# A change to a kernel

A Trainium2 kernel in Tile. Each change is traced through the code before it is run; then its result is given, and at the end why.

## The inputs

From the reference program:

~~~python
D_MODEL = 1024
BATCH = 1
SEQ = 256
DEPTH = 2
N_MIXERS = 2
ATTN_HEADS = 16
ATTN_HEAD_DIM = D_MODEL // ATTN_HEADS
ROT_DIM = ATTN_HEAD_DIM // 4
ROPE_THETA = 500000.0
MOBA_BLOCK = 256
MOBA_TOPK = 3
Q_CHUNK = 64
MLSTM_HEADS = 8
MLSTM_QK_DIM = D_MODEL // (2 * MLSTM_HEADS)
MLSTM_V_DIM = D_MODEL // MLSTM_HEADS
MLSTM_CHUNK = 64
GATE_SOFTCAP = 15.0
MLSTM_IN_WIDTH = 2 * MLSTM_HEADS * MLSTM_QK_DIM + MLSTM_HEADS * MLSTM_V_DIM + D_MODEL + 2 * MLSTM_HEADS
D_FF = ((8 * D_MODEL + 3 * 256 - 1) // (3 * 256)) * 256
RMS_EPS = 1e-6
kernel_name = "hybrid_moba_mlstm_swiglu"
_drawn_inputs = setup_inputs
def setup_inputs(seed: int = 0) -> dict:
    key = jax.random.key(seed)
    ks = jax.random.split(key, 16)
    n_attn = (DEPTH + 1) // 2
    n_mlstm = DEPTH // 2
    out_scale = (2 * DEPTH) ** -0.5
    def dense(k, shape, fan_in, scale=1.0):
        return jax.random.normal(k, shape, jnp.float32) * (scale * fan_in ** -0.5)
    def gain(k, shape):
        return 1.0 + 0.02 * jax.random.normal(k, shape, jnp.float32)
    x = jax.random.normal(ks[0], (BATCH, SEQ, D_MODEL), jnp.float32)
    attn_norm = gain(ks[1], (n_attn, D_MODEL))
    attn_w_qkv = dense(ks[2], (n_attn, D_MODEL, 3 * D_MODEL), D_MODEL)
    attn_w_o = dense(ks[3], (n_attn, D_MODEL, D_MODEL), D_MODEL, out_scale)
    mlstm_norm = gain(ks[4], (n_mlstm, D_MODEL))
    mlstm_w_in = dense(ks[5], (n_mlstm, D_MODEL, MLSTM_IN_WIDTH), D_MODEL)
    i_bias = 0.1 * jax.random.normal(ks[6], (n_mlstm, MLSTM_HEADS), jnp.float32)
    f_bias = (jnp.linspace(3.0, 6.0, MLSTM_HEADS, dtype=jnp.float32)[None, :]
              + 0.1 * jax.random.normal(ks[7], (n_mlstm, MLSTM_HEADS), jnp.float32))
    mlstm_b_gates = jnp.concatenate([i_bias, f_bias], axis=-1)
    mlstm_head_norm = gain(ks[8], (n_mlstm, D_MODEL))
    mlstm_w_out = dense(ks[9], (n_mlstm, D_MODEL, D_MODEL), D_MODEL, out_scale)
    ffn_norm = gain(ks[10], (DEPTH, D_MODEL))
    ffn_w_gate_up = dense(ks[11], (DEPTH, D_MODEL, 2 * D_FF), D_MODEL)
    ffn_w_down = dense(ks[12], (DEPTH, D_FF, D_MODEL), D_FF, out_scale)
    final_norm = gain(ks[13], (D_MODEL,))
    return {"x": x, "attn_norm": attn_norm, "attn_w_qkv": attn_w_qkv, "attn_w_o": attn_w_o,
            "mlstm_norm": mlstm_norm, "mlstm_w_in": mlstm_w_in, "mlstm_b_gates": mlstm_b_gates,
            "mlstm_head_norm": mlstm_head_norm, "mlstm_w_out": mlstm_w_out,
            "ffn_norm": ffn_norm, "ffn_w_gate_up": ffn_w_gate_up, "ffn_w_down": ffn_w_down,
            "final_norm": final_norm}
def setup_inputs(seed=0):
    import zlib
    import numpy as np
    out = dict(_drawn_inputs(seed))
    spreads = {}
    factors = {'attn_norm': 8.0,
     'mlstm_norm': 4.339,
     'mlstm_head_norm': 8.0,
     'ffn_norm': 4.773,
     'final_norm': 2.739}
    for name, (base, spread) in spreads.items():
        noise = np.random.default_rng([zlib.crc32(name.encode()), seed]).standard_normal(out[name].shape)
        drawn = base * np.exp(spread * noise) if base else spread * noise
        out[name] = __import__('jax').numpy.asarray(drawn.astype(out[name].dtype))
    for name, factor in factors.items():
        out[name] = (out[name] * factor).astype(out[name].dtype)
    return out
~~~

## The kernel

This version passes the check below. Parts that the changes do not touch are left out, as marked.

~~~python
from contextlib import ExitStack
from heapq import heappop, heappush
from itertools import islice
import concourse.bass as bass
import concourse.tile as tile
from concourse import mybir
from concourse._compat import with_exitstack
F32 = mybir.dt.float32
F32R = mybir.dt.float32r
BF16 = mybir.dt.bfloat16
AF = mybir.ActivationFunctionType
ALU = mybir.AluOpType
PSUM = bass.MemoryType.PSUM
P = 128
S = 256
NF = 8
NJ = 22
EPS = 1e-6
LOOK = 4
A_LOOK = 4
ORDER = (0, 4, 5, 6, 1, 7, 1)
V1 = 4
WBUFS = 8
RAW = 4
LAG = 6
WARM = 16
A_D1, A_X, A_D2, A_N, A_D3, A_L, A_D4, A_O1, A_O2 = 0.5, 1, 3, 1, 1, 1.5, 0.5, 1, 1
A_O3, A_D5, A_D6, A_E, A_R, A_S, A_S2, A_W = 1, 2, 0, 1, 5, 6, 1.5, 1
A_START, A_STEP, A_T, A_V = 26, 3.0, 8, 14
M_START, M_STEP, M_A, M_B, M_C, M_G2, M_G3 = 32, 5, 1.5, 12, 22, 23, 28
C_COS, C_SIN, C_AMASK, C_ID = 0, 256, 512, 768
C_EMASK, C_TRIU, C_TRIS, C_ID2, C_END = 896, 1152, 1280, 1408, 1416
V_ATTN, V_FFN0, V_MLSTM, V_FFN1, V_HEAD, V_BIAS, V_END = 0, 8, 16, 24, 32, 40, 56
def unit_names():
    def each(name, ids):
        return [(name, i, h) for i in ids for h in range(2)]
    def outer(name):
        return [(name + "*", k, 0) for k in range(NF)]
    def a_units():
        n, v = [], each("av", range(4))
        parts = {0: [v[0:4]], 1: [v[4:4 + V1 // 4], v[4 + V1 // 4:]]}
        for i in ORDER:
            n += parts[i].pop(0) if i < 4 else each("aqk", [i])
        return n
    def ffn(l):
        n = outer(f"gu{l}")
        nd = 0
        for j in range(4, NJ):
            while nd <= j - LAG and j >= 6:
                n.append((f"d{l}", nd // 2, nd % 2))
                nd += 1
            n += each(f"gu{l}", [j])
        return n + [(f"d{l}", i // 2, i % 2) for i in range(nd, NJ)]
    n = outer("aqk") + a_units() + each("ao", range(4)) + ffn(0)
    n += outer("mqk") + each("mv", (0, 1)) + each("mo", (0, 1)) + each("mv", (2, 3)) + each("mo", (2, 3))
    n += each("mout", range(4)) + ffn(1)
    return n
@with_exitstack
def trunk_kernel(ctx: ExitStack, tc: tile.TileContext, x, w, wg, fw, tab, out):
# ... lines 60 to 62 left out
    const = ctx.enter_context(tc.tile_pool(name="const", bufs=1))
    pad_pool = ctx.enter_context(tc.tile_pool(name="pad", bufs=1))
    def pad(pool, n):
        t = pool.tile([P, n], F32, name=f"pad{len(pads)}", bufs=1)
        nc.gpsimd.memset(t[:, 0:1], 0.0)
        pads.append(t)
    pads = []
    pad(pad_pool, 56)
    raw_pool = ctx.enter_context(tc.tile_pool(name="raw", bufs=RAW))
    w_pool = ctx.enter_context(tc.tile_pool(name="wsplit", bufs=WBUFS))
    xp = ctx.enter_context(tc.tile_pool(name="xp", bufs=1))
    sm = ctx.enter_context(tc.tile_pool(name="small", bufs=2))
    ps_pool = ctx.enter_context(tc.tile_pool(name="ps", bufs=4, space=PSUM))
    acc_pool = ctx.enter_context(tc.tile_pool(name="acc", bufs=4, space=PSUM))
    ctx.enter_context(tc.manual_schedule(engines={mybir.EngineType.PE}))
    vector_scalar = {mybir.EngineType.DVE, mybir.EngineType.Activation}
    def ps_tile():
        return ps_pool.tile([P, 512], F32, name="ps", tag="ps")
    def acc_tile():
        return acc_pool.tile([P, 512], F32, name="acc", tag="acc")
    warm = const.tile([P, S], BF16, name="warm")
    nc.gpsimd.memset(warm, 0.0)
    wps = acc_tile()
    for _ in range(WARM):
        nc.tensor.matmul(wps[:, 0:S], lhsT=warm[:, 0:P], rhs=warm, start=True, stop=True)
    dummy = const.tile([P, 1], F32, name="dummy")
# ... lines 89 to 91 left out
    XV = xp.tile([P, V_END + NF * S], F32, name="XV")
    vt = XV[:, 0:V_END]
    X = XV[:, V_END:].rearrange("p (f t) -> p f t", f=NF)
    tab_t = const.tile([P, C_END], F32, name="tab_t")
    raws = []
    split = {}
    def pieces(c):
        return (slice(0, S), slice(S, 1024)) if c == 0 else (slice(0, 1024),)
    def load(upto):
        while len(raws) < min(upto, len(names)):
            c = len(raws)
            raw = raw_pool.tile([P, 1024], F32, name="raw", tag="raw")
# ... lines 104 to 113 left out
    def low(c, sl):
        wh, wl = split[c]
        nc.vector.tensor_sub(wl[:, sl], raws[c][:, sl], wh[:, sl].bitcast(F32))
    def prefetch(upto, lag=0):
        for c in range(len(split), min(upto, len(names))):
            load(c + RAW - 1)
            wh, wl = (w_pool.tile([P, 1024], F32R, name=a, tag=a) for a in ("wh", "wl"))
            split[c] = (wh, wl)
            cuts = (0, S, 512, 1024) if c == 0 else (0, 512, 1024) if c == 1 else (0, 1024)
            for sl in map(slice, cuts, cuts[1:]):
                nc.scalar.copy(wh[:, sl], raws[c][:, sl])
                lows.append((c, sl))
                if len(lows) > lag:
                    low(*lows.pop(0))
                if c < NF and sl.start == 0:
                    n0.feed(c)
        while len(lows) > lag:
            low(*lows.pop(0))
    wlag = [0]
    look = [LOOK]
    def unit(name, i, h):
        c = index[(name, i, h)]
        prefetch(c + 1 + look[0], wlag[0])
        return split[c]
# ... lines 138 to 141 left out
    meancol = const.tile([P, 1], F32, name="meancol")
    nc.gpsimd.memset(meancol, 1.0 / 1024.0)
    mhalf = const.tile([P, 2], F32, name="mhalf")
    nc.gpsimd.memset(mhalf, -0.5)
    def mm(o, lhsT, rhs, start, stop):
        nc.tensor.matmul(o, lhsT=lhsT, rhs=rhs, start=start, stop=stop, skip_group_check=True)
    def mm3(o, a, b, start, stop):
        mm(o, a[0], b[0], start, False)
        mm(o, a[0], b[1], False, False)
        mm(o, a[1], b[0], False, stop)
    class Norm:
        def __init__(self, col):
            self.col = col
            self.h = xp.tile([P, NF, S], F32R, name="xh", tag="xh")
            self.l = xp.tile([P, NF, S], F32R, name="xl", tag="xl")
            self.ssum = None
            self.order = ExitStack()
        def feed(self, f):
            wc = vt[:, self.col + f:self.col + f + 1]
            nc.scalar.activation(self.h[:, f], X[:, f], AF.Copy, scale=wc)
            nc.vector.scalar_tensor_tensor(out=self.l[:, f], in0=X[:, f], scalar=wc,
                                           in1=self.h[:, f].bitcast(F32), op0=ALU.mult, op1=ALU.subtract)
        def square(self, f):
            xs = X[:, f:f + 2].rearrange("p f t -> p (f t)")
            if self.ssum is None:
                self.ssum = sm.tile([P, 512], F32, name="ssum", tag="ssum", bufs=1)
                nc.scalar.activation(self.ssum, xs, AF.Square)
            else:
                sq = sm.tile([P, 512], F32, name="sq", tag="sq")
                nc.scalar.activation(sq, xs, AF.Square)
                nc.gpsimd.tensor_add(self.ssum, self.ssum, sq)
            if f == NF - 2:
                nc.gpsimd.tensor_add(self.ssum[:, 0:S], self.ssum[:, 0:S], self.ssum[:, S:512])
        def mean(self):
            ms = acc_tile()
            for t in range(2):
                mm(ms[:, t:t + 1], self.ssum[:, t * P:(t + 1) * P], meancol, True, True)
            self.r = sm.tile([P, 2], F32, name="r", tag="r")
            nc.vector.tensor_scalar(self.r, ms[:, 0:2], EPS, None, op0=ALU.add)
            nc.gpsimd.tensor_tensor(out=self.r, in0=self.r, in1=mhalf, op=ALU.pow)
        def rows(self):
            pb = acc_tile()
            for t in range(2):
                nc.tensor.transpose(pb[:, t * P:(t + 1) * P], self.r[:, t:t + 1].to_broadcast([P, P]), ident)
            self.R = sm.tile([P, S], F32, name="R", tag="R", bufs=1)
            nc.scalar.copy(self.R, pb[:, 0:S])
        def R2(self):
            return self.R.unsqueeze(1).to_broadcast([P, 2, S])
        def x(self, f):
            return (self.h[:, f], self.l[:, f])
        def xt(self, f, t):
            return (self.h[:, f, t * P:(t + 1) * P], self.l[:, f, t * P:(t + 1) * P])
    def pair_block(name, i, n, bank):
        for k in range(NF):
            if k % 4 == 0:
                u = unit(name, i, k // 4)
            for g in range(2):
                o = (k % 4) * S + g * P
                mm3(bank[:, g * S:(g + 1) * S], (u[0][:, o:o + P], u[1][:, o:o + P]), n.x(k),
                    k == 0 and g == 0, k == NF - 1)
            yield
    def first_block(name, n, hooks={}):
        banks = [ps_tile() for _ in range(4)]
        for k in range(NF):
            u = unit(name + "*", k, 0)
            for i in range(4):
                for g in range(2):
                    o = i * S + g * P
                    mm3(banks[i][:, g * S:(g + 1) * S], (u[0][:, o:o + P], u[1][:, o:o + P]), n.x(k),
                        k == 0 and g == 0, k == NF - 1)
            if k == 0:
                n.order.close()
                for f in range(0, NF, 2):
                    n.square(f)
            if k == (5 if n is n0 else 4):
                n.mean()
            if k == 6:
                n.rows()
            if k in hooks:
                hooks[k]()
        return banks
    def tok_block(name, i0, n, evict, later):
        banks = [acc_tile() for _ in range(2)]
        for k in range(NF):
            if k % 2 == 0:
                u = unit(name, i0 + k // 4, k // 2 % 2)
            for t in range(2):
                wh, wl = (a[:, (k % 2) * 512:(k % 2 + 1) * 512] for a in u)
                mm3(banks[t], n.xt(k, t), (wh, wl), k == 0, k == NF - 1)
                yield
        later(evict, i0 // 2, banks)
    class Stream:
        def __init__(self, *gens):
            self.gens = list(gens)
            self.pos = 0
            self.queue = []
            self.count = 0
        def at(self, pos, f, *args):
            heappush(self.queue, (pos, self.count, f, args))
            self.count += 1
        def later(self, d, f, *args):
            self.at(self.pos + d, f, *args)
        def when(self, pos, ready, f, *args):
            def attempt():
                if ready():
                    f(*args)
                else:
                    self.later(0.5, attempt)
            self.at(pos, attempt)
        def step(self):
            while self.gens:
                ready, gen = self.gens[0]
                if not ready():
                    return False
                self.gens[0] = (always, gen)
                if next(gen, self) is not self:
                    self.pos += 1
                    return True
                self.gens.pop(0)
            return False
        def run(self):
            while self.queue:
                if self.pos < self.queue[0][0] and self.step():
                    continue
                pos, _, f, args = heappop(self.queue)
                self.pos = max(self.pos, pos)
                f(*args)
            while self.step():
                pass
    def always():
        return True
    def out_tiles(acc, u, rhs, first, last, fs=range(NF)):
        for f in fs:
            o = f * P
            mm3(acc[f // 2][:, (f % 2) * S:(f % 2 + 1) * S], (u[0][:, o:o + P], u[1][:, o:o + P]), rhs,
                first and f % 2 == 0, last)
    def out_steps(acc, name, i, src):
        u, rhs = unit(name, i // 2, i % 2), src.pop(i)
        for b in range(4):
            out_tiles(acc, u, rhs, False, False, fs=(2 * b, 2 * b + 1))
            yield
    def out_start(acc, name, src):
        steps = []
        for bs in ((0, 1), (2, 3)):
            acc.extend(acc_tile() for _ in bs)
            for i in range(2):
                if bs[0] == 0:
                    steps.append((unit(name, 0, i), src.pop(i)))
                u, rhs = steps[i]
                for b in bs:
                    out_tiles(acc, u, rhs, i == 0, False, fs=(2 * b, 2 * b + 1))
                    yield
    def residual(acc, b):
        xs = X[:, 2 * b:2 * b + 2].rearrange("p f t -> p (f t)")
        nc.vector.tensor_add(xs, xs, acc[b])
# ... lines 297 to 309 left out
    def tok_tiles(acc, u, h, t, c, last):
        sl, cs = slice(t * P, (t + 1) * P), slice(c * 512, (c + 1) * 512)
        mm3(acc[2 * t + c], (h[0][:, sl], h[1][:, sl]), (u[0][:, cs], u[1][:, cs]), False, last)
    def finish_last(acc, steps, fwb, fp):
        for t in range(2):
            ss = sm.tile([P, 4], F32, name="ss", tag="fss")
            y = fp.tile([P, 1024], F32, name="yout", tag="yout")
            for c in range(2):
# ... lines 318 to 320 left out
                sq = fp.tile([P, 512], F32, name="fsq", tag="fsq")
# ... lines 322 to 327 left out
            for c in range(2):
# ... lines 329 to 334 left out
                nc.sync.dma_start(out=out[t * P:(t + 1) * P, cs], in_=y[:, cs])
    n = n0 = Norm(V_ATTN)
    prefetch(NF - 1)
    banks = first_block("aqk", n)
    gw = const.tile([P, NF, 16], F32, name="gw")
    nc.sync.dma_start(out=gw, in_=wg)
    gws = const.tile([P, NF, 32], F32R, name="gws")
    nc.scalar.copy(gws[:, :, 0:16], gw)
    nc.vector.tensor_sub(gws[:, :, 16:32], gw, gws[:, :, 0:16].bitcast(F32))
    emask = const.tile([P, S], BF16, name="emask")
    nc.gpsimd.tensor_copy(emask, tab_t[:, C_EMASK:C_EMASK + S])
    idb = const.tile([P, P], BF16, name="idb")
# ... lines 347 to 349 left out
    sel = const.tile([P, 8], F32R, name="sel")
    nc.gpsimd.tensor_copy(sel, tab_t[:, C_ID2:C_ID2 + 8])
    AR = const.tile([P, 384], F32R, name="AR")
    nc.gpsimd.memset(AR.bitcast(F32), 0.0)
    def stacks(pool, mv, bufs, ubufs=2, later=None):
        u = pool.tile([P, 1024], F32R, name="u", tag="u", bufs=ubufs)
        nc.scalar.copy(u[:, 0:512], mv)
        st = pool.tile([P, 2, 768], F32R, name="stk", tag="stk", bufs=bufs)
        def rest():
            nc.vector.tensor_sub(u[:, 512:1024], mv, u[:, 0:512].bitcast(F32))
            for hh in range(2):
                r = slice(hh * 64, hh * 64 + 64)
                nc.sync.dma_start(out=st[0:64, hh].bitcast(F32), in_=u[r, 0:768].bitcast(F32))
                nc.sync.dma_start(out=st[64:128, hh, 0:512].bitcast(F32), in_=u[r, 512:1024].bitcast(F32))
                nc.sync.dma_start(out=st[64:128, hh, 512:768].bitcast(F32), in_=u[r, 0:256].bitcast(F32))
        if later is None:
            rest()
        else:
            later(rest)
        return st
    def dots(o, T, a0, na, m0, nm):
        a = T[:, 256 + a0:256 + a0 + na]
        mm(o, a, T[:, m0:m0 + nm], True, False)
        mm(o, a, T[:, 512 + m0:512 + m0 + nm], False, True)
    with ExitStack() as actx:
        ap = actx.enter_context(tc.tile_pool(name="attn", bufs=3))
        ap1 = actx.enter_context(tc.tile_pool(name="attn1", bufs=1))
        Cr = ap1.tile([P, S], F32, name="Cr")
        Sr = ap1.tile([P, S], F32, name="Sr")
# ... lines 379 to 381 left out
        VT = ap1.tile([P, 2, 16, P], F32R, name="VT")
        swap = [8 + i if i < 8 else i - 8 if i < 16 else i for i in range(32)]
        st = {}
        def rotary(hp, bank):
            b3 = bank.rearrange("p (g t) -> p g t", g=2)
            qk = ap.tile([P, 512], F32, name="qk", tag="qk", bufs=2)
            sh = ap.tile([P, 512], F32, name="sh", tag="sh", bufs=2)
            qk3, sh3 = (a.rearrange("p (g t) -> p g t", g=2) for a in (qk, sh))
            nc.vector.stream_shuffle(sh, bank, swap)
            nc.vector.tensor_mul(qk3, b3, Cr.unsqueeze(1).to_broadcast([P, 2, S]))
            nc.gpsimd.tensor_mul(sh3, sh3, Sr.unsqueeze(1).to_broadcast([P, 2, S]))
            nc.gpsimd.tensor_add(qk, qk, sh)
            def stack():
                st[hp] = stacks(ap, qk, 3, later=lambda f: main.later(A_S2, lambda: (f(), stacked.add(hp))))
            main.later(A_S, stack)
        evicted = set()
        stacked = set()
        def v_evict(n0, banks, part=0):
            for t in range(2):
                dst = VT[:, t, n0 * 8:n0 * 8 + 8].rearrange("p (h two) d -> p h (two d)", two=2)
                hi = dst.rearrange("p h (c d) -> p h c d", d=64)[:, :, 0::3]
                src = banks[t].rearrange("p (h two d) -> p h two d", two=2, d=64)
                if part == 0:
                    nc.scalar.activation(hi, src, AF.Copy, scale=n.r[:, t:t + 1])
                    continue
                for o in range(2):
                    nc.vector.scalar_tensor_tensor(out=dst[:, :, 64 + o * 64:128 + o * 64], in0=src[:, :, o],
                                                   scalar=n.r[:, t:t + 1], in1=hi[:, :, o].bitcast(F32),
                                                   op0=ALU.mult, op1=ALU.subtract)
            if part == 0:
                main.later(A_E, v_evict, n0, banks, 1)
            else:
                evicted.add(n0)
        pr = {}
        def scores(h):
            T = st[h // 2][:, h % 2]
            sc = ps_tile()
            dots(sc[:, 0:P], T, 0, P, 0, P)
            dots(sc[:, P:384], T, P, P, 0, S)
            main.later(A_D1, softmax, h, sc)
        def softmax(h, sc):
            mx = sm.tile([P, 2], F32, name="mx", tag="mx", bufs=3)
            ss = sm.tile([P, 2], F32, name="ss", tag="ss", bufs=3)
            pt = ap.tile([P, 384], F32, name="p", tag="p", bufs=5)
            for t, sl, ms in ((1, slice(P, 384), slice(0, S)), (0, slice(0, P), slice(P, S))):
                nc.vector.tensor_tensor_reduce(out=pt[:, sl], in0=sc[:, sl], in1=amask[:, ms], scale=-0.125,
                                               scalar=3.0e38, op0=ALU.add, op1=ALU.min, accum_out=mx[:, t:t + 1])
            main.later(A_X, exps, h, pt, mx, ss)
        def exps(h, pt, mx, ss):
            for t, sl in ((1, slice(P, 384)), (0, slice(0, P))):
                nc.scalar.activation(pt[:, sl], pt[:, sl], AF.Exp, bias=mx[:, t:t + 1], scale=-1.0,
                                     accum_out=ss[:, t:t + 1])
            main.later(A_D2, recip, h, pt, ss)
        def recip(h, pt, ss):
            nc.vector.reciprocal(ss, ss)
            main.later(A_N, normalize, h, pt, ss)
        def normalize(h, pt, ss):
            for t, sl in ((0, slice(0, P)), (1, slice(P, 384))):
                nc.scalar.activation(pt[:, sl], pt[:, sl], AF.Copy, scale=ss[:, t:t + 1])
            pr[h] = pt
        pT = {}
        def transposes(h):
            pt = pr.pop(h)
            tp = ps_tile()
            for i in range(3):
                nc.tensor.transpose(tp[:, i * P:(i + 1) * P], pt[:, i * P:(i + 1) * P], ident)
            main.later(A_D3, halves, h, tp)
        def halves(h, tp):
            ph = ap.tile([P, 384], F32R, name="ph", tag="ph", bufs=3)
            pl = ap.tile([P, 384], F32R, name="pl", tag="pl", bufs=3)
            nc.scalar.copy(ph, tp[:, 0:384])
            main.later(A_L, lows_p, h, tp, ph, pl)
        def lows_p(h, tp, ph, pl):
            pT[h] = (ph, pl)
            nc.vector.tensor_sub(pl, tp[:, 0:384], ph.bitcast(F32))
        ot = {}
        pair = {}
        def values(h):
            hp, hh = h // 2, h % 2
            if hh == 0:
                pair[hp] = ps_tile()
            po = pair[hp]
            c = hh * S
            a = pT.pop(h)
            mm(po[:, c:c + S], VT[:, 0, h], a[0][:, 0:S], True, False)
            mm(po[:, c:c + S], VT[:, 0, h], a[1][:, 0:S], False, False)
            mm(po[:, c + P:c + S], VT[:, 1, h], a[0][:, S:384], False, False)
            mm(po[:, c + P:c + S], VT[:, 1, h], a[1][:, S:384], False, True)
            if hh == 0:
                return
            main.later(A_D4, heads_out, hp, po)
        def heads_out(hp, po):
            o = ap.tile([P, S], F32, name="o", tag="o", bufs=2)
            for hh in range(2):
                r, q = slice(hh * 64, hh * 64 + 64), slice(64 - hh * 64, 128 - hh * 64)
                nc.scalar.copy(o[r, :], po[q, hh * S:(hh + 1) * S])
            main.later(A_O1, out_sum, hp, po, o)
        def out_sum(hp, po, o):
            for hh in range(2):
                r = slice(hh * 64, hh * 64 + 64)
                nc.vector.tensor_add(o[r, :], po[r, hh * S:(hh + 1) * S], o[r, :])
            main.later(A_O2, out_split, hp, o)
        def out_split(hp, o):
            oh = ap.tile([P, S], F32R, name="oh", tag="oh", bufs=4)
            ol = ap.tile([P, S], F32R, name="ol", tag="ol", bufs=4)
            nc.scalar.copy(oh, o)
            main.later(A_O3, out_low, hp, o, oh, ol)
        def out_low(hp, o, oh, ol):
            nc.vector.tensor_sub(ol, o, oh.bitcast(F32))
            ot[hp] = (oh, ol)
        def qk(hp):
            b = ps_tile()
            yield from pair_block("aqk", hp, n, b)
            main.later(A_D5, rotary, hp, b)
        acc = []
        blocks = [tok_block("av", 2 * i, n, v_evict, lambda *a: main.later(A_D6, *a)) for i in range(2)]
        parts = {0: [blocks[0]], 1: [islice(blocks[1], V1), blocks[1]]}
        main = Stream(*[(always, parts[i].pop(0) if i < 4 else qk(i)) for i in ORDER],
                      ((lambda: 0 in ot and 1 in ot), out_start(acc, "ao", ot)), *[((lambda hp=hp: hp in ot), out_steps(acc, "ao", hp, ot)) for hp in range(2, 7)])
        for hp in range(4):
            main.at(A_R * hp, rotary, hp, banks[hp])
        for h in range(16):
            s0 = A_START + A_STEP * h
            main.when(s0, lambda h=h: h // 2 in stacked, scores, h)
            main.when(s0 + A_T, lambda h=h: h in pr, transposes, h)
            main.when(s0 + A_V, lambda h=h: h in pT and h // 8 in evicted, values, h)
        with tc.manual_schedule(engines=vector_scalar):
            wlag[0], look[0] = A_W, A_LOOK
            main.run()
            wlag[0], look[0] = 0, LOOK
            prefetch(len(split))
        n = finish(acc, [(unit("ao", 3, 1), ot.pop(7))], V_FFN0)
    def ffn(l, n, fp, col):
        hid = {}
        last_phase = col is None
        if last_phase:
            fwb = fp.tile([P, 1024], F32, name="fwb", bufs=1)
            nc.sync.dma_start(out=fwb, in_=fw)
        def post(j, bank):
            t = fp.tile([P, 512], F32, name="tgu", tag="tgu", bufs=2)
            nc.vector.tensor_mul(t.rearrange("p (g t) -> p g t", g=2), bank.rearrange("p (g t) -> p g t", g=2),
                                 n.R2())
            s = fp.tile([P, S], F32, name="sil", tag="sil", bufs=2)
            nc.scalar.activation(s, t[:, 0:S], AF.Silu)
            hd = fp.tile([P, S], F32, name="hd", tag="hd", bufs=2)
            nc.vector.tensor_mul(hd, s, t[:, S:512])
            hh = fp.tile([P, S], F32R, name="hh", tag="hh", bufs=7)
            hl = fp.tile([P, S], F32R, name="hl", tag="hl", bufs=7)
            nc.scalar.copy(hh, hd)
            nc.vector.tensor_sub(hl, hd, hh.bitcast(F32))
            hid[j] = (hh, hl)
        banks = first_block(f"gu{l}", n)
        for j in range(4):
            post(j, banks[j])
        acc = []
        def down(j):
            u = unit(f"d{l}", j // 2, j % 2)
            if not acc:
                acc.extend(acc_tile() for _ in range(4))
                if last_phase:
                    for b in range(4):
                        t, c = b // 2, b % 2
                        for i in range(4):
                            nc.tensor.matmul(acc[b][:, i * P:(i + 1) * P], lhsT=X[:, 4 * c + i, t * P:(t + 1) * P],
                                             rhs=ident, start=i == 0, stop=False, is_transpose=True,
                                             skip_group_check=True)
            if last_phase:
                for b in range(4):
                    tok_tiles(acc, u, hid[j], b // 2, b % 2, False)
                hid.pop(j)
            else:
                out_tiles(acc, u, hid.pop(j), j == 0, False)
        nd = 0
        for j in range(4, NJ):
            while nd <= j - LAG and j >= 6:
                down(nd)
                nd += 1
            b = ps_tile() if j > 4 else acc_tile()
            for _ in pair_block(f"gu{l}", j, n, b):
                pass
            post(j, b)
        last = (NJ - 2, NJ - 1) if last_phase else (NJ - 1,)
        while nd < last[0]:
            down(nd)
            nd += 1
        steps = [(unit(f"d{l}", j // 2, j % 2), hid.pop(j)) for j in last]
        if last_phase:
            return finish_last(acc, steps, fwb, fp)
        return finish(acc, steps, col)
    with tc.tile_pool(name="ffn0", bufs=2) as fp:
        n = ffn(0, n, fp, V_MLSTM)
    with ExitStack() as mctx:
        mp = mctx.enter_context(tc.tile_pool(name="ml", bufs=2))
        m1 = mctx.enter_context(tc.tile_pool(name="ml1", bufs=1))
        pad(m1, 48)
        VV = m1.tile([P, 2, 8, 258], F32R, name="VV")
        nc.gpsimd.memset(VV[:, :, :, 128:129].bitcast(F32), 1.0)
        nc.gpsimd.memset(VV[:, :, :, 257:258].bitcast(F32), 0.0)
        og = m1.tile([P, 2, 1024], F32, name="og")
        graw = m1.tile([32, S], F32, name="graw", tag="rows")
        def gates_0():
            gp = acc_tile()
            for k in range(NF):
                for i in range(2):
                    mm(gp[0:32, 0:S], gws[:, k], n.x(k)[i], k == 0 and i == 0, k == NF - 1 and i == 1)
            nc.scalar.copy(graw, gp[0:32, 0:S])
        G = m1.tile([P, 2, 16], F32, name="G")
        logf = m1.tile([P, 2, 8], F32, name="logf")
        bias = m1.tile([P, 3, 8], F32, name="bias")
        em = m1.tile([P, 2, 8], F32, name="em")
        def gates_1():
# ... lines 593 to 604 left out
            e = m1.tile([P, 2, 8], F32, name="ge")
            nc.vector.scalar_tensor_tensor(out=e, in0=gf, scalar=-1.0, in1=gf, op0=ALU.mult, op1=ALU.max)
            nc.scalar.activation(e, e, AF.Exp, scale=-1.0)
            d = m1.tile([P, 2, 8], F32, name="gd")
            z = m1.tile([P, 2, 8], F32, name="gz")
# ... lines 610 to 612 left out
            z2 = m1.tile([P, 2, 8], F32, name="gz2")
            nc.vector.tensor_mul(z2, z, z)
            p = m1.tile([P, 2, 8], F32, name="gpoly")
# ... lines 616 to 622 left out
        banks = first_block("mqk", n, {4: gates_0, 6: gates_1})
        mst = {}
        for hp in range(4):
            qkt = m1.tile([P, 512], F32, name=f"mqk{hp}")
            nc.vector.tensor_mul(qkt.rearrange("p (g t) -> p g t", g=2),
                                 banks[hp].rearrange("p (g t) -> p g t", g=2), n.R2())
            mst[hp] = qkt
        def v_evict2(i, banks):
            for t in range(2):
                src = banks[t].rearrange("p (h d) -> p h d", d=P)
                vh = VV[:, t, 4 * i:4 * i + 4, 0:P]
                vl = VV[:, t, 4 * i:4 * i + 4, 129:257]
                nc.scalar.activation(vh, src, AF.Copy, scale=n.r[:, t:t + 1])
                nc.vector.scalar_tensor_tensor(out=vl, in0=src, scalar=n.r[:, t:t + 1], in1=vh.bitcast(F32),
                                               op0=ALU.mult, op1=ALU.subtract)
        zrow = m1.tile([8, S], F32, name="zrow")
        nc.gpsimd.memset(zrow, 0.0)
        mrow = m1.tile([8, S], F32, name="mrow")
        frow = m1.tile([8, S], F32, name="frow")
        def gates_2():
# ... lines 643 to 651 left out
            rows = m1.tile([8, 512], F32, name="rows", tag="rows")
# ... lines 653 to 662 left out
        def gates_3():
            mp_ = ps_tile()
            for t in range(2):
                nc.tensor.transpose(mp_[:, t * 8:(t + 1) * 8], mrow[:, t * P:(t + 1) * P], ident[0:8, 0:8])
            nc.scalar.activation(em.rearrange("p a b -> p (a b)"), mp_[:, 0:16], AF.Exp, scale=-2.0)
        pmat = {}
        def heads_e(h):
            ep = ps_tile()
            mm(ep[:, 0:384], sel[:, h:h + 1].to_broadcast([P, P]), AR, True, False)
            mm(ep[:, 0:S], idb, emask, False, True)
            E = mp.tile([P, 384], F32, name="E", tag="E", bufs=2)
            for i, b in enumerate((1, 0, 2)):
                nc.scalar.activation(E[:, i * P:(i + 1) * P], ep[:, i * P:(i + 1) * P], AF.Exp,
                                     bias=bias[:, b, h:h + 1])
            pmat[h] = E
        def heads_a(h):
            E = pmat[h]
            T = mst[h // 2][:, h % 2]
            sp = ps_tile()
            dots(sp[:, P:384], T, 0, P, 0, S)
            dots(sp[:, 0:P], T, P, P, P, P)
            nc.vector.scalar_tensor_tensor(out=E, in0=sp[:, 0:384], scalar=0.125, in1=E, op0=ALU.mult, op1=ALU.mult)
            ph = mp.tile([P, 384], F32R, name="mph", tag="mph", bufs=3)
            pl = mp.tile([P, 384], F32R, name="mpl", tag="mpl", bufs=3)
            nc.scalar.copy(ph, E)
            nc.vector.tensor_sub(pl, E, ph.bitcast(F32))
            pmat[h] = (ph, pl)
        ym = {}
        hpre = {}
        def heads_b(h, t):
            if t == 0:
                hpre[h] = (mp.tile([P, 2, 144], F32, name="hpre", tag="hpre", bufs=2)[:, :, 0:129],
                           sm.tile([P, 8], F32, name="hsc", tag="hsc", bufs=3))
            ph, pl = pmat[h]
            hp_, sc = hpre[h]
            sq = mp.tile([P, P], F32, name="hsq", tag="hsq", bufs=1)
# ... lines 699 to 713 left out
            y = mp.tile([P, 2, P], F32, name="y", tag="y", bufs=3)
# ... lines 715 to 719 left out
        def heads_c(h):
            y = ym.pop(h)
            tp = ps_tile()
            for t in range(2):
                nc.tensor.transpose(tp[:, t * P:(t + 1) * P], y[:, t], ident)
            yh = mp.tile([P, S], F32R, name="yh", tag="yh", bufs=5)
            yl = mp.tile([P, S], F32R, name="yl", tag="yl", bufs=5)
            hn = vt[:, V_HEAD + h:V_HEAD + h + 1]
            nc.scalar.activation(yh, tp[:, 0:S], AF.Copy, scale=hn)
            nc.vector.scalar_tensor_tensor(out=yl, in0=tp[:, 0:S], scalar=hn, in1=yh.bitcast(F32), op0=ALU.mult,
                                           op1=ALU.subtract)
            yt[h] = (yh, yl)
        def o_evict(i, banks):
            rh = sm.tile([P, 2], F32, name="rh", tag="rh")
            nc.vector.tensor_scalar(rh, n.r, 0.5, None, op0=ALU.mult)
            for t in range(2):
                o = og[:, t, i * 512:(i + 1) * 512]
                nc.scalar.activation(o, banks[t], AF.Tanh, scale=rh[:, t:t + 1])
                nc.vector.tensor_scalar(o, o, 0.5, 0.5, op0=ALU.mult, op1=ALU.add)
        acc = []
        main = Stream((always, tok_block("mv", 0, n, v_evict2, lambda *a: main.later(0, *a))), (always, tok_block("mo", 0, n, o_evict, lambda *a: main.later(0, *a))),
                      (always, tok_block("mv", 2, n, v_evict2, lambda *a: main.later(0, *a))), (always, tok_block("mo", 2, n, o_evict, lambda *a: main.later(0, *a))),
                      ((lambda: 0 in yt and 1 in yt), out_start(acc, "mout", yt)), *[((lambda h=h: h in yt), out_steps(acc, "mout", h, yt)) for h in range(2, 7)])
        def m_stacks(hp):
            mst[hp] = stacks(mp, mst[hp], 2, 1)
        main.at(M_G2, gates_2)
        main.at(M_G3, gates_3)
        for hp in range(4):
# ... lines 748 to 758 left out
    with tc.tile_pool(name="ffn1", bufs=2) as fp:
        ffn(1, n, fp, None)
def _tables():
# ... lines 762 to 776 left out
    t[:, C_EMASK:C_EMASK + S] = np.tile(np.where(i <= j, 0.0, -30000.0), (1, 2))
# ... lines 778 to 783 left out
def _chunks(d):
    import numpy as np
    def cols(a, c0, c1):
        return a[:, c0:c1].reshape(8, P, c1 - c0).transpose(1, 0, 2)
    def pair(a, ca, cb, h):
        u = np.stack([cols(a, ca, ca + P), cols(a, cb, cb + P)], axis=2)
        return u[:, 4 * h:4 * h + 4].reshape(P, 1024)
    def wide(a, c0, i, h):
        k = (i % 2) * 4 + h * 2
        return cols(a, c0 + (i // 2) * 512, c0 + (i // 2) * 512 + 512)[:, k:k + 2].reshape(P, 1024)
    def rows(a, i, h):
        return a[(2 * i + h) * P:(2 * i + h + 1) * P]
    wq, wo = d["attn_w_qkv"][0], d["attn_w_o"][0]
    wi, wu = d["mlstm_w_in"][0], d["mlstm_w_out"][0]
    out = []
    pairs = {"aqk": (wq, 1024, 0), "mqk": (wi, 0, 512)}
    for l in range(2):
        pairs[f"gu{l}"] = (d["ffn_w_gate_up"][l], 0, 2816)
    for n, i, h in unit_names():
        if n.endswith("*"):
            a, ca, cb = pairs[n[:-1]]
            c = np.stack([a[i * P:(i + 1) * P, c0:c0 + 512].reshape(P, 4, P) for c0 in (ca, cb)], axis=2)
            c = c.reshape(P, 1024)
        elif n in pairs:
# ... lines 808 to 823 left out
def kernel(**inputs):
# ... lines 825 to 828 left out
    def col(v):
        return v.reshape(8, P).T
# ... lines 831 to 843 left out
    args = [nc.dram_tensor(k, v.shape, mybir.dt.from_np(v.dtype), kind="ExternalInput").ap()
            for k, v in arrays.items()]
    args.append(nc.dram_tensor("out", (S, 1024), F32, kind="ExternalOutput").ap())
# ... lines 847 to 851 left out
~~~

## The check

Each version is built for the chip and then run in the instruction-level simulator with its race detector on. The run must end, and the outputs must be finite and agree with the reference within bounds. A version can fail by a data race, a semaphore race, a deadlock, NaN or inf, wrong values, a read of memory that it has not written, or a refusal by the build. The simulator fills memory that was never written with NaN and refuses most reads of bytes that still belong to an earlier tile. Tile gives a tile its slot at its first write; tiles of one tag take their slots in the order in which the code first writes them, while other ready work may be reordered; a deadlock over slots is found when the kernel is built.

## Change 1, to the kernel above

~~~diff
--- before.py
+++ after.py
@@ -18,15 +18,12 @@
 EPS = 1e-6
 LOOK = 4
 A_LOOK = 4
-ORDER = (0, 4, 5, 6, 1, 7, 1)
-V1 = 4
 WBUFS = 8
 RAW = 4
 LAG = 6
 WARM = 16
-A_D1, A_X, A_D2, A_N, A_D3, A_L, A_D4, A_O1, A_O2 = 0.5, 1, 3, 1, 1, 1.5, 0.5, 1, 1
-A_O3, A_D5, A_D6, A_E, A_R, A_S, A_S2, A_W = 1, 2, 0, 1, 5, 6, 1.5, 1
-A_START, A_STEP, A_T, A_V = 26, 3.0, 8, 14
+A_PAIR = (9, 18, 27, 36, 48, 57, 65, 73)
+A_U, A_T, A_V, A_W = -4, 6, 12, 1
 M_START, M_STEP, M_A, M_B, M_C, M_G2, M_G3 = 32, 5, 1.5, 12, 22, 23, 28
 C_COS, C_SIN, C_AMASK, C_ID = 0, 256, 512, 768
 C_EMASK, C_TRIU, C_TRIS, C_ID2, C_END = 896, 1152, 1280, 1408, 1416
@@ -36,12 +33,6 @@
         return [(name, i, h) for i in ids for h in range(2)]
     def outer(name):
         return [(name + "*", k, 0) for k in range(NF)]
-    def a_units():
-        n, v = [], each("av", range(4))
-        parts = {0: [v[0:4]], 1: [v[4:4 + V1 // 4], v[4 + V1 // 4:]]}
-        for i in ORDER:
-            n += parts[i].pop(0) if i < 4 else each("aqk", [i])
-        return n
     def ffn(l):
         n = outer(f"gu{l}")
         nd = 0
@@ -51,7 +42,8 @@
                 nd += 1
             n += each(f"gu{l}", [j])
         return n + [(f"d{l}", i // 2, i % 2) for i in range(nd, NJ)]
-    n = outer("aqk") + a_units() + each("ao", range(4)) + ffn(0)
+    n = outer("aqkv") + each("aqk", [2]) + each("av", [2]) + each("aqk", [3]) + each("av", [3])
+    n += each("aqk", range(4, 8)) + each("ao", range(4)) + ffn(0)
     n += outer("mqk") + each("mv", (0, 1)) + each("mo", (0, 1)) + each("mv", (2, 3)) + each("mo", (2, 3))
     n += each("mout", range(4)) + ffn(1)
     return n
@@ -200,15 +192,17 @@
                 mm3(bank[:, g * S:(g + 1) * S], (u[0][:, o:o + P], u[1][:, o:o + P]), n.x(k),
                     k == 0 and g == 0, k == NF - 1)
             yield
-    def first_block(name, n, hooks={}):
+    def first_block(name, n, hooks={}, pairs=4):
         banks = [ps_tile() for _ in range(4)]
         for k in range(NF):
             u = unit(name + "*", k, 0)
-            for i in range(4):
+            for i in range(pairs):
                 for g in range(2):
                     o = i * S + g * P
                     mm3(banks[i][:, g * S:(g + 1) * S], (u[0][:, o:o + P], u[1][:, o:o + P]), n.x(k),
                         k == 0 and g == 0, k == NF - 1)
+            for t in range(4 - pairs):
+                mm3(banks[pairs + t], n.xt(k, t), (u[0][:, 512:1024], u[1][:, 512:1024]), k == 0, k == NF - 1)
             if k == 0:
                 n.order.close()
                 for f in range(0, NF, 2):
@@ -335,7 +329,7 @@
                 nc.sync.dma_start(out=out[t * P:(t + 1) * P, cs], in_=y[:, cs])
     n = n0 = Norm(V_ATTN)
     prefetch(NF - 1)
-    banks = first_block("aqk", n)
+    banks = first_block("aqkv", n, pairs=2)
     gw = const.tile([P, NF, 16], F32, name="gw")
     nc.sync.dma_start(out=gw, in_=wg)
     gws = const.tile([P, NF, 32], F32R, name="gws")
@@ -381,60 +375,68 @@
         pad(ap1, 16)
         VT = ap1.tile([P, 2, 16, P], F32R, name="VT")
         swap = [8 + i if i < 8 else i - 8 if i < 16 else i for i in range(32)]
-        st = {}
+        rq = {}
         def rotary(hp, bank):
             b3 = bank.rearrange("p (g t) -> p g t", g=2)
-            qk = ap.tile([P, 512], F32, name="qk", tag="qk", bufs=2)
+            qk = ap.tile([P, 512], F32, name="qk", tag="qk", bufs=3)
             sh = ap.tile([P, 512], F32, name="sh", tag="sh", bufs=2)
             qk3, sh3 = (a.rearrange("p (g t) -> p g t", g=2) for a in (qk, sh))
             nc.vector.stream_shuffle(sh, bank, swap)
             nc.vector.tensor_mul(qk3, b3, Cr.unsqueeze(1).to_broadcast([P, 2, S]))
             nc.gpsimd.tensor_mul(sh3, sh3, Sr.unsqueeze(1).to_broadcast([P, 2, S]))
             nc.gpsimd.tensor_add(qk, qk, sh)
-            def stack():
-                st[hp] = stacks(ap, qk, 3, later=lambda f: main.later(A_S2, lambda: (f(), stacked.add(hp))))
-            main.later(A_S, stack)
+            rq[hp] = qk
+        us = {}
+        def split_qk(hp):
+            qk = rq.pop(hp)
+            u = ap.tile([P, 1024], F32R, name="u", tag="u", bufs=3)
+            nc.scalar.copy(u[:, 0:512], qk)
+            def low_u():
+                nc.vector.tensor_sub(u[:, 512:1024], qk, u[:, 0:512].bitcast(F32))
+                us[hp] = u
+            main.later(1.5, low_u)
         evicted = set()
-        stacked = set()
-        def v_evict(n0, banks, part=0):
-            for t in range(2):
-                dst = VT[:, t, n0 * 8:n0 * 8 + 8].rearrange("p (h two) d -> p h (two d)", two=2)
-                hi = dst.rearrange("p h (c d) -> p h c d", d=64)[:, :, 0::3]
-                src = banks[t].rearrange("p (h two d) -> p h two d", two=2, d=64)
+        def v_evict(i, banks, part=0):
+            for t in range(2):
+                dst = VT[:, t, i * 8:i * 8 + 8]
+                src = banks[t].rearrange("p (h d) -> p h d", d=64)
                 if part == 0:
-                    nc.scalar.activation(hi, src, AF.Copy, scale=n.r[:, t:t + 1])
-                    continue
-                for o in range(2):
-                    nc.vector.scalar_tensor_tensor(out=dst[:, :, 64 + o * 64:128 + o * 64], in0=src[:, :, o],
-                                                   scalar=n.r[:, t:t + 1], in1=hi[:, :, o].bitcast(F32),
-                                                   op0=ALU.mult, op1=ALU.subtract)
+                    nc.scalar.activation(dst[:, :, 0:64], src, AF.Copy, scale=n.r[:, t:t + 1])
+                else:
+                    nc.vector.scalar_tensor_tensor(out=dst[:, :, 64:128], in0=src, scalar=n.r[:, t:t + 1],
+                                                   in1=dst[:, :, 0:64].bitcast(F32), op0=ALU.mult, op1=ALU.subtract)
             if part == 0:
-                main.later(A_E, v_evict, n0, banks, 1)
+                main.later(1, v_evict, i, banks, 1)
             else:
-                evicted.add(n0)
-        pr = {}
-        def scores(h):
-            T = st[h // 2][:, h % 2]
-            sc = ps_tile()
-            dots(sc[:, 0:P], T, 0, P, 0, P)
-            dots(sc[:, P:384], T, P, P, 0, S)
-            main.later(A_D1, softmax, h, sc)
+                evicted.add(i)
+        def scores(hp):
+            u = us.pop(hp)
+            sc = [ps_tile() for _ in range(2)]
+            for o, a0, nm in ((0, 0, P), (P, P, S)):
+                for i, (al, ml) in enumerate(((0, 0), (0, 1), (1, 0))):
+                    for hh in range(2):
+                        r = slice(hh * 64, hh * 64 + 64)
+                        mm(sc[hh][:, o:o + nm], u[r, al * 512 + S + a0:al * 512 + S + a0 + P],
+                           u[r, ml * 512:ml * 512 + nm], i == 0, i == 2)
+            for hh in range(2):
+                main.later(0.5 + hh, softmax, 2 * hp + hh, sc[hh])
         def softmax(h, sc):
             mx = sm.tile([P, 2], F32, name="mx", tag="mx", bufs=3)
             ss = sm.tile([P, 2], F32, name="ss", tag="ss", bufs=3)
-            pt = ap.tile([P, 384], F32, name="p", tag="p", bufs=5)
+            pt = ap.tile([P, 384], F32, name="p", tag="p", bufs=4)
             for t, sl, ms in ((1, slice(P, 384), slice(0, S)), (0, slice(0, P), slice(P, S))):
                 nc.vector.tensor_tensor_reduce(out=pt[:, sl], in0=sc[:, sl], in1=amask[:, ms], scale=-0.125,
                                                scalar=3.0e38, op0=ALU.add, op1=ALU.min, accum_out=mx[:, t:t + 1])
-            main.later(A_X, exps, h, pt, mx, ss)
+            main.later(1, exps, h, pt, mx, ss)
         def exps(h, pt, mx, ss):
             for t, sl in ((1, slice(P, 384)), (0, slice(0, P))):
                 nc.scalar.activation(pt[:, sl], pt[:, sl], AF.Exp, bias=mx[:, t:t + 1], scale=-1.0,
                                      accum_out=ss[:, t:t + 1])
-            main.later(A_D2, recip, h, pt, ss)
+            main.later(1.5, recip, h, pt, ss)
         def recip(h, pt, ss):
             nc.vector.reciprocal(ss, ss)
-            main.later(A_N, normalize, h, pt, ss)
+            main.later(0.5, normalize, h, pt, ss)
+        pr = {}
         def normalize(h, pt, ss):
             for t, sl in ((0, slice(0, P)), (1, slice(P, 384))):
                 nc.scalar.activation(pt[:, sl], pt[:, sl], AF.Copy, scale=ss[:, t:t + 1])
@@ -445,66 +447,48 @@
             tp = ps_tile()
             for i in range(3):
                 nc.tensor.transpose(tp[:, i * P:(i + 1) * P], pt[:, i * P:(i + 1) * P], ident)
-            main.later(A_D3, halves, h, tp)
+            main.later(1, halves, h, tp)
         def halves(h, tp):
-            ph = ap.tile([P, 384], F32R, name="ph", tag="ph", bufs=3)
-            pl = ap.tile([P, 384], F32R, name="pl", tag="pl", bufs=3)
+            ph = ap.tile([P, 384], F32R, name="ph", tag="ph", bufs=4)
+            pl = ap.tile([P, 384], F32R, name="pl", tag="pl", bufs=4)
             nc.scalar.copy(ph, tp[:, 0:384])
-            main.later(A_L, lows_p, h, tp, ph, pl)
-        def lows_p(h, tp, ph, pl):
-            pT[h] = (ph, pl)
-            nc.vector.tensor_sub(pl, tp[:, 0:384], ph.bitcast(F32))
+            def low_p():
+                nc.vector.tensor_sub(pl, tp[:, 0:384], ph.bitcast(F32))
+                pT[h] = (ph, pl)
+            main.later(1, low_p)
         ot = {}
-        pair = {}
-        def values(h):
-            hp, hh = h // 2, h % 2
-            if hh == 0:
-                pair[hp] = ps_tile()
-            po = pair[hp]
-            c = hh * S
-            a = pT.pop(h)
-            mm(po[:, c:c + S], VT[:, 0, h], a[0][:, 0:S], True, False)
-            mm(po[:, c:c + S], VT[:, 0, h], a[1][:, 0:S], False, False)
-            mm(po[:, c + P:c + S], VT[:, 1, h], a[0][:, S:384], False, False)
-            mm(po[:, c + P:c + S], VT[:, 1, h], a[1][:, S:384], False, True)
-            if hh == 0:
-                return
-            main.later(A_D4, heads_out, hp, po)
-        def heads_out(hp, po):
-            o = ap.tile([P, S], F32, name="o", tag="o", bufs=2)
-            for hh in range(2):
-                r, q = slice(hh * 64, hh * 64 + 64), slice(64 - hh * 64, 128 - hh * 64)
-                nc.scalar.copy(o[r, :], po[q, hh * S:(hh + 1) * S])
-            main.later(A_O1, out_sum, hp, po, o)
-        def out_sum(hp, po, o):
-            for hh in range(2):
-                r = slice(hh * 64, hh * 64 + 64)
-                nc.vector.tensor_add(o[r, :], po[r, hh * S:(hh + 1) * S], o[r, :])
-            main.later(A_O2, out_split, hp, o)
-        def out_split(hp, o):
+        def values(hp):
+            po = ps_tile()
+            p = [pT.pop(2 * hp + hh) for hh in range(2)]
+            for s, c, q in ((0, 0, 0), (1, S, P)):
+                for i, (vl, pl) in enumerate(((0, 0), (0, 1), (1, 0))):
+                    for hh in range(2):
+                        mm(po[hh * 64:hh * 64 + 64, q:S], VT[:, s, 2 * hp + hh, vl * 64:vl * 64 + 64],
+                           p[hh][pl][:, c:c + S - q], s == 0 and i == 0, s == 1 and i == 2)
             oh = ap.tile([P, S], F32R, name="oh", tag="oh", bufs=4)
             ol = ap.tile([P, S], F32R, name="ol", tag="ol", bufs=4)
-            nc.scalar.copy(oh, o)
-            main.later(A_O3, out_low, hp, o, oh, ol)
-        def out_low(hp, o, oh, ol):
-            nc.vector.tensor_sub(ol, o, oh.bitcast(F32))
-            ot[hp] = (oh, ol)
+            main.later(1, nc.scalar.copy, oh, po[:, 0:S])
+            def low_o():
+                nc.vector.tensor_sub(ol, po[:, 0:S], oh.bitcast(F32))
+                ot[hp] = (oh, ol)
+            main.later(2, low_o)
         def qk(hp):
             b = ps_tile()
             yield from pair_block("aqk", hp, n, b)
-            main.later(A_D5, rotary, hp, b)
+            main.later(1, rotary, hp, b)
         acc = []
-        blocks = [tok_block("av", 2 * i, n, v_evict, lambda *a: main.later(A_D6, *a)) for i in range(2)]
-        parts = {0: [blocks[0]], 1: [islice(blocks[1], V1), blocks[1]]}
-        main = Stream(*[(always, parts[i].pop(0) if i < 4 else qk(i)) for i in ORDER],
+        vb = tok_block("av", 2, n, lambda _, b: v_evict(1, b), lambda *a: main.later(0, *a))
+        main = Stream(*[(always, g) for g in (qk(2), islice(vb, 8), qk(3), vb, qk(4), qk(5), qk(6), qk(7))],
                       ((lambda: 0 in ot and 1 in ot), out_start(acc, "ao", ot)), *[((lambda hp=hp: hp in ot), out_steps(acc, "ao", hp, ot)) for hp in range(2, 7)])
-        for hp in range(4):
-            main.at(A_R * hp, rotary, hp, banks[hp])
-        for h in range(16):
-            s0 = A_START + A_STEP * h
-            main.when(s0, lambda h=h: h // 2 in stacked, scores, h)
-            main.when(s0 + A_T, lambda h=h: h in pr, transposes, h)
-            main.when(s0 + A_V, lambda h=h: h in pT and h // 8 in evicted, values, h)
+        for hp in range(2):
+            main.at(0, rotary, hp, banks[hp])
+        main.at(0.5, v_evict, 0, banks[2:4])
+        for hp, s0 in enumerate(A_PAIR):
+            main.when(s0 + A_U, lambda hp=hp: hp in rq, split_qk, hp)
+            main.when(s0, lambda hp=hp: hp in us, scores, hp)
+            for hh in range(2):
+                main.when(s0 + A_T + hh, lambda h=2 * hp + hh: h in pr, transposes, 2 * hp + hh)
+            main.when(s0 + A_V, lambda hp=hp: 2 * hp in pT and 2 * hp + 1 in pT and hp // 4 in evicted, values, hp)
         with tc.manual_schedule(engines=vector_scalar):
             wlag[0], look[0] = A_W, A_LOOK
             main.run()
@@ -800,7 +784,10 @@
     for l in range(2):
         pairs[f"gu{l}"] = (d["ffn_w_gate_up"][l], 0, 2816)
     for n, i, h in unit_names():
-        if n.endswith("*"):
+        if n == "aqkv*":
+            r = wq[i * P:(i + 1) * P]
+            c = np.concatenate([r[:, c0:c0 + P] for c0 in (1024, 0, 1152, 128)] + [r[:, 2048:2560]], axis=1)
+        elif n.endswith("*"):
             a, ca, cb = pairs[n[:-1]]
             c = np.stack([a[i * P:(i + 1) * P, c0:c0 + 512].reshape(P, 4, P) for c0 in (ca, cb)], axis=2)
             c = c.reshape(P, 1024)
~~~

### Trace

1. Hunks, in order.
- Constants: `ORDER`, `V1`, old `A_*` go; `A_PAIR`, `A_U`, `A_T`, `A_V`, `A_W` come.
- `unit_names`: chunks become `aqkv*`, aqk2, av2, aqk3, av3, aqk4..7, ao.
- `first_block(pairs=2)`: ps banks 0,1 hold K/Q pairs; banks 2,3 hold V for token tiles 0,1.
- `rotary`/`split_qk`: tags `qk` (3 bufs) and `u` (3); `stk` leaves the attention pool.
- `v_evict`: VT laid out as high 0:64, low 64:128 for every head.
- `scores(hp)`: two ps banks, 64-row operands. `softmax`..`normalize`: new delays, `p` 4 bufs.
- `halves`: `ph`/`pl` 4 bufs. `values(hp)`: one ps bank, output partitions 0:64 and 64:128, then `oh`/`ol`, 4 bufs.
- Stream list and its timing. `_chunks`: `aqkv*` layout.

2. Do the packed columns match the block? The host concatenates 1024, 0, 1152, 128, then 2048:2560, giving [128, 1024]. The block reads `o = i * S + g * P`: 0 is K pair 0, 128 is Q pair 0, 256 is K pair 1, 384 is Q pair 1. V reads 512:1024 with `n.xt(k, t)`, output [128, 512], one bank. Matches.

3. Is the unit order that of use? `tok_block("av", 2, ...)` calls av2/0 at k=0, av2/1 at k=2, av3/0 at k=4 and av3/1 at k=6. `islice(vb, 8)` covers k=0..3. qk(3) follows, then the rest, the same order as `unit_names`. For chunk c, `prefetch` makes c+4, whose slot of 8 belonged to c-4, already consumed by earlier PE code. Closed.

4. Scores arithmetic. `u` holds K high 0:256, Q high 256:512, then lows 512 on. For (o=0, a0=0, nm=128), the stationary operand is Q columns 256:384 and the moving one K 0:128; for (128, 128, 256), Q 384:512 against K 0:256. The products are hh, hl, lh. Row tiles at partitions 0 and 64 write different banks `sc[0]`, `sc[1]`, so the rule against row tiles sharing a bank is kept. The second `start` clears bits for a finished group only, and leaves data alone.

5. Values arithmetic. Transposed p has keys 0:128 for queries 0:256 in columns 0:256, and keys 128:256 for queries 128:256 in 256:384. s=0 reads 0:256 into `po[.., 0:256]`; s=1 reads 256:384 into 128:256. The two heads write quadrants 0-1 and 2-3 of one bank. Per the Trainium skill's PSUM page, `first_mm` clears only the quadrants written, so the second head's start does not wipe the first's bits. The VT halves line up with `vl * 64`. Values are right. F32R at output partition 64 is new here; the Trainium skill says column tiles may start there, while noting float32r forces the col_grp field. No printed line shows a refusal.

6. Stream positions. Each yield adds 1: qk(2) 0-8, vb 8-16, qk(3) 16-24, vb 24-32, qk(4) to 40, qk(5) to 48, qk(6) to 56, qk(7) to 64. Only then can `out_start` begin, at 64. Rotaries come at 9, 25, 41, 49, 57, 65. Splits at s0-4 = 5, 14, 23, 32, 44, 53, 61, 69 find `rq` filled; `us` follows before each s0.

7. Do four ps slots suffice? At 48: qk(5) until rotary at 49, values(3), and scores(4)'s two, four in all; qk(6) then asks for a fifth. It is held until softmax(8), whose inputs are already earlier on PE, and no DVE work before it needs later PE work. At 57: qk(6), qk(7), transpose 9, two scores, five again; `low_p` for head 9 and rotary(6) depend only on earlier PE work. These are stalls, not cycles.

8. Slots of `qk` and `u`: qk3 is written at 25 and qk0 was last read by `low_u` at 7. u3 is written at 32, u0 was read by scores at 9. Fine. `p` with 4: p0 is read by transposes at 15 and p4 comes at 28. Fine.

9. Slots of `oh`/`ol`, 4 each. Values run at s0+12: 21, 30, 39, 48, 60. `main.later(1, nc.scalar.copy, oh, po[:, 0:S])` first writes oh0 at 22, oh1 at 31, oh2 at 40, oh3 at 49, oh4 at 61. Who frees oh0? Only `out_start`, through `src.pop(0)`: its matmuls with i=0 run for banks 0,1 at steps 64 and 65 and for banks 2,3 at 68 and 69. So at 61 all four slots are live and the ACT copy of oh4 must wait for PE work around 69.

10. Can PE reach 69 while ACT is held at 61? Check pair 5: scores(5) at 57, softmax(10) due 57.5 and popped at 58, `exps` at 59, `recip` due 60.5 and popped at 61, `normalize` due 61.5 and popped at 62. The oh4 copy is due 61, hence popped before the normalize, and both are `nc.scalar`. `transposes(10)` is due at 63: it reads `pt` that this normalize writes, and stands on PE ahead of `out_start` at 64.

11. Does code order bind both queues? PE is under `manual_schedule(engines={mybir.EngineType.PE})` for the whole kernel, and `main.run()` stands inside `tc.manual_schedule(engines=vector_scalar)`. Nothing may hoist normalize(10) over the copy or `out_start` over transposes(10). The cycle: ACT copy oh4 <- release of oh0 <- PE `out_start` <- PE transposes(10) <- ACT normalize(10) <- ACT copy oh4.

12. Is the same pattern open in the old timing? There values(9) came at 67, and the `oh` copy of pair 4 at 68+1+1 = 70, just after the last oh0 matmul at step 69. The old positions kept clear of it; the new ones put pair 4 at 61, before any reader is emitted. The Python conditions `h in pr` and `hp in ot` look at emission, not slots, so they do not defer anything.

13. Remaining places: VT evictions finish at about 2 and 33, before values(0) and values(4). The `acc` banks of vb are released by 33, before `out_start`. `finish` and most of `kernel` are left out; nothing here rests on them.

14. Weighing: the indices, layouts and PSUM use hold. The column tile at partition 64 is a small chance of an earlier refusal. The five live `oh` tiles in four slots, with PE transposes between, close a cycle on every schedule that the manual order allows, and the slot check at build should find it. Deadlock is forecast.

Verdict before the run: it deadlocks (chance of passing: 7 in 100).

### Result

The version deadlocked.

~~~text
DeadlockException: Deadlock detected!
Tile raw_1363 (needed by I-1364, InstDMACopy from kernel.py::101) is waiting for a slot of tag 'raw' (without tag= or offset=, a tile's tag is its name) of pool 'raw' (bufs=4); all of that tag's slots are held by raw_1127, raw_1181, raw_1261, raw_1315.
Tile oh_1257 (needed by I-1276, InstTensorCopy from kernel.py::262) is waiting for a slot of tag 'oh' (without tag= or offset=, a tile's tag is its name) of pool 'attn' (bufs=4); all of that tag's slots are held by oh_1057, oh_681, oh_805, oh_940.
If the tiles on a line above must be live at the same time, raise bufs= for their tag or give some of them another tag.
  line 834, in kernel: with tile.TileContext(nc, schedule_with_timeline_sim=True) as tc:
~~~

## Trying a fix

Steps 9 to 11 found it. `oh_1257` is pair 4's tile; `oh_681`, `oh_805`, `oh_940` and `oh_1057` are pairs 0 to 3, filling `bufs=4`. The `raw_1363` line is likely a consequence. A fifth `oh` slot, and a fifth `ol`, keeps the new timing.

~~~diff
--- before.py
+++ after.py
@@ -466,6 +466,6 @@
                         mm(po[hh * 64:hh * 64 + 64, q:S], VT[:, s, 2 * hp + hh, vl * 64:vl * 64 + 64],
                            p[hh][pl][:, c:c + S - q], s == 0 and i == 0, s == 1 and i == 2)
-            oh = ap.tile([P, S], F32R, name="oh", tag="oh", bufs=4)
-            ol = ap.tile([P, S], F32R, name="ol", tag="ol", bufs=4)
+            oh = ap.tile([P, S], F32R, name="oh", tag="oh", bufs=5)
+            ol = ap.tile([P, S], F32R, name="ol", tag="ol", bufs=5)
             main.later(1, nc.scalar.copy, oh, po[:, 0:S])
             def low_o():
~~~

Pair 4 gets the fifth slot at 61. `oh5` is written at 70, after `out_start` has emitted its last pair 0 matmul at step 69; `oh6` at 78 and `oh7` at 86 follow the reads of pairs 1 and 2. The extra 2 KiB per partition is less than removing `stk` freed. The PSUM crossings at 57 and 65 wait only on earlier PE work. Remaining risks are the partition-64 matmuls and values never yet simulated. Chance of passing: 85 in 100.

The patched version was refused by the build.

~~~text
DOES NOT COMPILE: (Matmult: I-670)Source Kernel "kernel:"File "kernel.py",line 139 [INTERNAL_ERROR] [NCC_IXCG864] ISA check failed
 6# 0x00005631D261859B in bin/walrus_driver
[cut]
~~~

### A second try, on top of the first

The first try's cause held: the deadlock is gone and a second fault shows. Line 139 is the matmul inside `mm`, so I-670 names no caller. Pair 0's tile was `oh_681`, and `values(0)` emits 12 matmuls just before it, likely I-669 to I-680; I-670 is then the first with `hh` = 1. Its F32R output starts at partition 64, set by `po[hh * 64:hh * 64 + 64, q:S]`. The Trainium skill's PSUM page says float32r matmuls force the full column group, which likely clashes with that start. Both heads must write partitions 0:64 in separate column halves. They then share quadrants, so head 1's start must follow head 0's last product. The odd head crosses to 64:128 by an ACT copy, as the original `heads_out` did. No other printed matmul starts its output above partition 0.

~~~diff
--- before.py
+++ after.py
@@ -461,14 +461,19 @@
             po = ps_tile()
             p = [pT.pop(2 * hp + hh) for hh in range(2)]
-            for s, c, q in ((0, 0, 0), (1, S, P)):
-                for i, (vl, pl) in enumerate(((0, 0), (0, 1), (1, 0))):
-                    for hh in range(2):
-                        mm(po[hh * 64:hh * 64 + 64, q:S], VT[:, s, 2 * hp + hh, vl * 64:vl * 64 + 64],
+            for hh in range(2):
+                for s, c, q in ((0, 0, 0), (1, S, P)):
+                    for i, (vl, pl) in enumerate(((0, 0), (0, 1), (1, 0))):
+                        mm(po[0:64, hh * S + q:hh * S + S], VT[:, s, 2 * hp + hh, vl * 64:vl * 64 + 64],
                            p[hh][pl][:, c:c + S - q], s == 0 and i == 0, s == 1 and i == 2)
+            o = ap.tile([P, S], F32, name="o", tag="o", bufs=2)
             oh = ap.tile([P, S], F32R, name="oh", tag="oh", bufs=5)
             ol = ap.tile([P, S], F32R, name="ol", tag="ol", bufs=5)
-            main.later(1, nc.scalar.copy, oh, po[:, 0:S])
+            def high_o():
+                for hh in range(2):
+                    nc.scalar.copy(o[hh * 64:hh * 64 + 64, :], po[0:64, hh * S:(hh + 1) * S])
+                nc.scalar.copy(oh, o)
+            main.later(1, high_o)
             def low_o():
-                nc.vector.tensor_sub(ol, po[:, 0:S], oh.bitcast(F32))
+                nc.vector.tensor_sub(ol, o, oh.bitcast(F32))
                 ot[hp] = (oh, ol)
             main.later(2, low_o)
~~~

Every values matmul now starts its output at partition 0, and each head's group ends before the next start clears bits. `o` is written one position after `values` and read at the next, so two slots suffice. Its 2 KiB, with the 2 KiB for `oh` and `ol`, stays below what the change freed. `po` is released earlier. The main risk is the row-tiled F32R scores at partition 64, if the build refuses those too, and values not yet simulated. Chance of passing: 80 in 100.

The patched version passed the check.

The passing run bears out the float32r reading in `values` and that five `oh` slots suffice; it was not run on a chip. It cures both faults and gives up the interleaving of the two heads on separate column tiles, with three ScalarE copies per pair for one. "head 1's start must follow head 0's last product" is too strong: one start for the whole bank, on the first matmul, would allow interleaving. "Its F32R output" is wrong as well: `ps_tile` is `F32`, and it is the operands that are float32r. "Both heads must write partitions 0:64" is also too strong: only the start at partition 0 is needed, and the original `values` wrote all 128 partitions from there. The copy through `o` was not tested alone.

## Why change 1 failed

Under `manual_schedule` each listed engine keeps emission order, so a write on it that waits for a slot holds back all later work on that engine. If the last reader of each of the tag's slots comes later in that order, on a listed engine and behind work that needs what the held engine does after the write, the wait never ends. That follows from the code and the message. The old timing protected these lines: the fifth pair's first write came after the last read of the first pair's tile.

The second fault is a rule of the build, borne out by the refusal and by the passing run: a float32r matmul may not start its output at partition 64. Per the Trainium skill's PSUM page such a matmul forces the full column group, which is the likely reason; the message names only a failed ISA check. The original kernel started every printed `values` output at partition 0 and crossed halves by a ScalarE copy.

On a chip. The build stops while the instructions are being ordered, so no program exists and nothing reaches a chip.

The trace in hindsight. Steps 9 to 11 decided the deadlock. Step 12's count for the old kernel also holds.

One number in step 13 is early by one: `v_evict(1, ...)` is popped at 33 and its second part at 34, so the `acc` banks of `vb` are released by 34, not 33. That is still before `values(4)` and `out_start`, so nothing rests on it. The trace did not foresee the `raw` line, which is likely a side effect of the same stall.

Step 5 raised the doubt about float32r outputs at partition 64, and step 14 weighed it as a small chance while saying that the PSUM use holds. The build refused it once the deadlock was gone. The patched version no longer writes there. It leaves step 4's scores unchanged, so its pass covers them, operands at partition 64 included.

To carry over. When a change re-times emission under a fixed engine order, check for each tile of a tag whether the tile that comes `bufs` later is first written before that tile's last reader is emitted. If it is, look for work on that reader's engine, up to and including the reader itself, that depends, directly or through other engines, on the blocked write or on work behind it. Check separately the partition at which each matmul's output starts against its dtype: a deadlock can hide that refusal.
